# Packing the input weights and the sample recurrent states on the host so that each is moved by whole-tile DMAs

A Trainium2 kernel in raw Bass, reviewed for correctness before it was run.

## The reference

~~~python
import jax, jax.numpy as jnp
from jax import lax
import numpy as np
D_MODEL = 1024
BATCH = 1
SEQ = 2048
DEPTH = 1
DEC_BATCH = 8
DEC_SEQ = 4
PAST_LEN = 16384
PAGE_SIZE = 128
D_MIX = D_MODEL
GROUP_W = D_MIX // 4
N_HEADS = 4
HEAD_K = GROUP_W // N_HEADS
HEAD_V = GROUP_W // N_HEADS
GLA_RANK = 16
GATE_NORM = 16.0
CONV_W = 3
POOL_WINDOWS = (2, 4, 8, 16)
POOL_GROUP = GROUP_W // len(POOL_WINDOWS)
POOL_BUF = max(POOL_WINDOWS) - 1
N_META = 16
CHUNK = 16
EPS = 1e-6
COLS = (('a_q', GROUP_W), ('a_k', GROUP_W), ('a_v', GROUP_W), ('a_lr', GLA_RANK), ('a_z', GROUP_W),
        ('b_b', GROUP_W), ('b_c', GROUP_W), ('b_v', GROUP_W), ('b_z', GROUP_W),
        ('c_q', GROUP_W), ('c_f', GROUP_W), ('c_i', GROUP_W), ('c_z', GROUP_W),
        ('d_v', GROUP_W), ('d_z', GROUP_W))
D_IN = sum(w for _, w in COLS)
kernel_name = 'hymba_gla_conv_hgrn2_pool_step'
F32 = jnp.float32
def _split_cols(p):
    out = {}
    off = 0
    for name, w in COLS:
        out[name] = p[..., off:off + w]
        off += w
    return out
def _rmsnorm(x, g):
    xf = x.astype(F32)
    y = xf * lax.rsqrt(jnp.mean(xf * xf, axis=-1, keepdims=True) + EPS)
    return (y * g.astype(F32)).astype(x.dtype)
def _head_rmsnorm(o, g):
    bsz, T, H, Dh = o.shape
    of = o.astype(F32)
    y = of * lax.rsqrt(jnp.mean(of * of, axis=-1, keepdims=True) + EPS)
    return (y.reshape(bsz, T, H * Dh) * g.astype(F32)).astype(o.dtype)
def _lower_bounds(gamma):
    p = jax.nn.softmax(gamma.astype(F32), axis=0)
    c = jnp.cumsum(p, axis=0)
    return c - c[0:1]
def _chunked_gated_linear(q, k, v, log_a, s0):
    bsz, T, H, DK = q.shape
    DV = v.shape[-1]
    C = min(CHUNK, T)
    n = -(-T // C)
    pad = n * C - T
    def blocks(a):
        a = jnp.pad(a.astype(F32), ((0, 0), (0, pad), (0, 0), (0, 0)))
        return a.reshape(bsz, n, C, H, a.shape[-1]).transpose(1, 0, 3, 2, 4)
    causal = jnp.tril(jnp.ones((C, C), dtype=bool))[None, None, :, :, None]
    def step(S, blk):
        qc, kc, vc, gc = blk
        b = jnp.cumsum(gc, axis=2)
        decay = jnp.exp(jnp.where(causal, b[:, :, :, None, :] - b[:, :, None, :, :], -jnp.inf))
        scores = jnp.einsum('bhtd,bhsd,bhtsd->bhts', qc, kc, decay)
        o = (jnp.einsum('bhts,bhsv->bhtv', scores, vc)
             + jnp.einsum('bhtd,bhdv->bhtv', qc * jnp.exp(b), S))
        b_last = b[:, :, -1, :]
        S = (jnp.exp(b_last)[..., None] * S
             + jnp.einsum('bhsd,bhsv->bhdv', kc * jnp.exp(b_last[:, :, None, :] - b), vc))
        return S, o
    S, o = lax.scan(step, s0.astype(F32), (blocks(q), blocks(k), blocks(v), blocks(log_a)))
    o = o.transpose(1, 0, 3, 2, 4).reshape(bsz, n * C, H, DV)[:, :T]
    return o.astype(v.dtype), S.astype(s0.dtype)
def _layer(x, l, s_gla, s_conv, s_hgrn, s_pool, pos0, lb,
           norm_pre, norm_post, w_in, gla_w_a2, gla_b_a, gla_norm, conv_w,
           hgrn_norm, pool_w, pool_scale, w_out):
    bsz, T, _ = x.shape
    dt = x.dtype
    h = _rmsnorm(x, norm_pre[l])
    c = _split_cols(h @ w_in[l])
    def heads(a):
        return a.reshape(bsz, T, N_HEADS, -1)
    q_a = c['a_q'] * HEAD_K ** -0.5
    log_a = jax.nn.log_sigmoid((c['a_lr'] @ gla_w_a2[l] + gla_b_a[l]).astype(F32)) / GATE_NORM
    o_a, s_gla_new = _chunked_gated_linear(heads(q_a), heads(c['a_k']), heads(c['a_v']), heads(log_a), s_gla)
    o_a = (_head_rmsnorm(o_a, gla_norm[l]) * jax.nn.silu(c['a_z'])).astype(dt)
    u_b = c['b_c'] * c['b_v']
    ext_b = jnp.concatenate([s_conv.astype(u_b.dtype), u_b], axis=1)
    conv = sum(ext_b[:, j:j + T] * conv_w[l, j] for j in range(CONV_W))
    o_b = (c['b_b'] * conv * jax.nn.silu(c['b_z'])).astype(dt)
    s_conv_new = ext_b[:, T:]
    fx = c['c_f'].astype(F32)
    lb_l = lb[l]
    log_f = jnp.logaddexp(jnp.log(lb_l), jnp.log1p(-lb_l) + jax.nn.log_sigmoid(fx))
    k_c = (1.0 - lb_l) * jax.nn.sigmoid(-fx)
    q_c = jax.nn.silu(c['c_q']) * HEAD_K ** -0.5
    o_c, s_hgrn_new = _chunked_gated_linear(heads(q_c), heads(k_c), heads(c['c_i']), heads(log_f), s_hgrn)
    o_c = (_head_rmsnorm(o_c, hgrn_norm[l]) * jax.nn.silu(c['c_z'])).astype(dt)
    u_d = c['d_v']
    ext_d = jnp.concatenate([s_pool.astype(u_d.dtype), u_d], axis=1)
    cs = jnp.pad(jnp.cumsum(ext_d.astype(F32), axis=1), ((0, 0), (1, 0), (0, 0)))
    pos = pos0 + jnp.arange(T)
    hi = POOL_BUF + 1
    groups = []
    for g, w in enumerate(POOL_WINDOWS):
        sl = slice(g * POOL_GROUP, (g + 1) * POOL_GROUP)
        win = cs[:, hi:hi + T, sl] - cs[:, hi - w:hi - w + T, sl]
        cnt = jnp.minimum(pos + 1, w).astype(F32)[None, :, None]
        groups.append(win / cnt - u_d[..., sl].astype(F32))
    pooled = jnp.stack(groups, axis=2)
    o_d = jnp.einsum('btgc,gcd->btgd', pooled, pool_w[l].astype(F32)).reshape(bsz, T, GROUP_W)
    o_d = (o_d * pool_scale[l] * jax.nn.silu(c['d_z'])).astype(dt)
    s_pool_new = ext_d[:, T:]
    mix = jnp.concatenate([o_a, o_b, o_c, o_d], axis=-1)
    x = x + _rmsnorm(mix @ w_out[l], norm_post[l])
    return x, s_gla_new, s_conv_new, s_hgrn_new, s_pool_new
def setup_inputs(seed: int = 0) -> dict:
    key = jax.random.key(seed)
    ks = jax.random.split(key, 19)
    def nrm(k, shape, scale):
        return jax.random.normal(k, shape, jnp.float32) * scale
    return {
        'x_prompt': nrm(ks[0], (BATCH, SEQ, D_MODEL), 1.0),
        'x_sample': nrm(ks[1], (DEC_BATCH, DEC_SEQ, D_MODEL), 1.0),
        'state_gla': nrm(ks[2], (DEPTH, DEC_BATCH, N_HEADS, HEAD_K, HEAD_V), 0.5),
        'state_conv': nrm(ks[3], (DEPTH, DEC_BATCH, CONV_W - 1, GROUP_W), 1.0),
        'state_hgrn': nrm(ks[4], (DEPTH, DEC_BATCH, N_HEADS, HEAD_K, HEAD_V), 0.5),
        'state_pool': nrm(ks[5], (DEPTH, DEC_BATCH, POOL_BUF, GROUP_W), 1.0),
        'meta_tokens': nrm(ks[6], (N_META, D_MODEL), 1.0),
        'norm_pre': 1.0 + nrm(ks[7], (DEPTH, D_MODEL), 0.1),
        'norm_post': 1.0 + nrm(ks[8], (DEPTH, D_MODEL), 0.1),
        'w_in': nrm(ks[9], (DEPTH, D_MODEL, D_IN), D_MODEL ** -0.5),
        'gla_w_a2': nrm(ks[10], (DEPTH, GLA_RANK, GROUP_W), GLA_RANK ** -0.5),
        'gla_b_a': nrm(ks[11], (DEPTH, GROUP_W), 0.1),
        'gla_norm': 1.0 + nrm(ks[12], (DEPTH, GROUP_W), 0.1),
        'conv_w': nrm(ks[13], (DEPTH, CONV_W, GROUP_W), CONV_W ** -0.5),
        'hgrn_gamma': nrm(ks[14], (DEPTH, GROUP_W), 1.0),
        'hgrn_norm': 1.0 + nrm(ks[15], (DEPTH, GROUP_W), 0.1),
        'pool_w': nrm(ks[16], (DEPTH, len(POOL_WINDOWS), POOL_GROUP, POOL_GROUP), POOL_GROUP ** -0.5),
        'pool_scale': 1.0 + nrm(ks[17], (DEPTH, GROUP_W), 0.1),
        'w_out': nrm(ks[18], (DEPTH, D_MIX, D_MODEL), D_MIX ** -0.5),
    }
def reference(x_prompt, x_sample, state_gla, state_conv, state_hgrn, state_pool,
              meta_tokens, norm_pre, norm_post, w_in, gla_w_a2, gla_b_a, gla_norm,
              conv_w, hgrn_gamma, hgrn_norm, pool_w, pool_scale, w_out):
    lb = _lower_bounds(hgrn_gamma)
    weights = (norm_pre, norm_post, w_in, gla_w_a2, gla_b_a, gla_norm, conv_w,
               hgrn_norm, pool_w, pool_scale, w_out)
    bp = x_prompt.shape[0]
    dt = x_prompt.dtype
    meta = jnp.broadcast_to(meta_tokens.astype(dt)[None], (bp, N_META, D_MODEL))
    hp = jnp.concatenate([meta, x_prompt], axis=1)
    hs = x_sample
    z_rec = jnp.zeros((bp, N_HEADS, HEAD_K, HEAD_V), dt)
    z_conv = jnp.zeros((bp, CONV_W - 1, GROUP_W), dt)
    z_pool = jnp.zeros((bp, POOL_BUF, GROUP_W), dt)
    pg, pc, ph, pp = [], [], [], []
    sg, sc, sh, sp = [], [], [], []
    for l in range(DEPTH):
        hp, a, b, c, d = _layer(hp, l, z_rec, z_conv, z_rec, z_pool, 0, lb, *weights)
        pg.append(a); pc.append(b); ph.append(c); pp.append(d)
        hs, a, b, c, d = _layer(hs, l, state_gla[l], state_conv[l], state_hgrn[l], state_pool[l],
                                PAST_LEN, lb, *weights)
        sg.append(a); sc.append(b); sh.append(c); sp.append(d)
    y_prompt = hp[:, N_META:]
    return (y_prompt, hs, jnp.stack(pg), jnp.stack(pc), jnp.stack(ph), jnp.stack(pp),
            jnp.stack(sg), jnp.stack(sc), jnp.stack(sh), jnp.stack(sp))
_drawn_inputs = setup_inputs
def setup_inputs(seed=0):
    import zlib
    import numpy as np
    out = dict(_drawn_inputs(seed))
    spreads = {}
    factors = {}
    for name, (base, spread) in spreads.items():
        noise = np.random.default_rng([zlib.crc32(name.encode()), seed]).standard_normal(out[name].shape)
        drawn = base * np.exp(spread * noise) if base else spread * noise
        out[name] = __import__('jax').numpy.asarray(drawn.astype(out[name].dtype))
    for name, factor in factors.items():
        out[name] = (out[name] * factor).astype(out[name].dtype)
    return out
~~~

## The kernel before

This version passed the check below.

Parts that the change does not touch are left out, as marked.

~~~python
from contextlib import ExitStack
import concourse.bass as bass
from concourse import mybir
F32 = mybir.dt.float32
F16 = mybir.dt.float16
BF16 = mybir.dt.bfloat16
U8 = mybir.dt.uint8
ACT = mybir.ActivationFunctionType
ALU = mybir.AluOpType
D = 1024
KD = D // 128
GW = 256
NCF, NCU = 319, 1024
HK = 64
RANK = 16
LRG = 3
LRP = 2 * RANK * LRG
SEQ = 2048
META = 16
DB, DS = 8, 4
T0 = META + DB * DS
TT = 256
CH = 128
NT = SEQ // TT
POOLB = 15
EPS = 1e-6
SH = 16.0
SW = 256.0
CS = 1.0 / (SH * SW)
OS = 1.0 / SW
LEVELS = (64, 32, 16, 8, 4, 2, 1)
DIAG = len(LEVELS)
SCALE = (1.0 / 16.0, 1.0)
COL = dict(a_q=0, a_k=256, a_v=512, a_lr=768, a_z=784, b_b=1040, b_c=1296, b_v=1552, b_z=1808,
           c_q=2064, c_f=2320, c_i=2576, c_z=2832, d_v=3088, d_z=3344)
ORDER = ("a_q", "a_k", "c_q", "c_f", "a_v", "c_i", "d_v", "d_z", "a_z", "c_z", "b_b", "b_c", "b_v", "b_z")
AT = {g: n * GW for n, g in enumerate(ORDER)}
NU = 2 * len(ORDER)
NSTAGE = 8
GATES = (("D", "A", "C", "B"), ("D", "A", "B", "C"))
def place(i, g):
    return GATES[min(i, 1)].index(g)
READER = dict(tin=("tcp", 1), lr=("lr", 1), la=("lls", 1), c_f=("zf", 1), c_q=("cqe", 1), a_q=("q", 1), a_k=("k", 1),
# ... lines 44 to 65 left out
SECTION = dict(A=0, B=2, C=4, D=6)
FILLS = fill_order()
FILL = {f: n for n, f in enumerate(FILLS)}
LB0 = 2 + META + DB * (2 + DS)
LD0 = 32 + DB * (POOLB + DS)
SIGNALS = dict(
# ... lines 72 to 85 left out
FIRST = dict(yst=16, ssx=1, rln=1, rs=1, xn=1, xt=2, hhi=2, hlo=2, vi=1, gs=16, ge=8, gm=16, sc=20, am=20,
# ... lines 87 to 104 left out
def program(nc, a, outs):
    ctx = ExitStack()
    with ctx:
        def sb(name, shape, dt=F32):
            return ctx.enter_context(nc.sbuf_tensor(name, shape, dt))
        def ps(name, cols=512):
            return ctx.enter_context(nc.psum_tensor(name, [128, cols], F32))
# ... lines 112 to 120 left out
        XIN = sb("xin", [128, D])
        XRES = sb("xres", [128, D])
        gpost = sb("gpost", [128, D])
        G = [sb(f"G{n}", [128, 2, TT]) for n in range(3)]
        A = [sb(f"A{n}", [128, 4, CH]) for n in range(2)]
        VI = sb("VI", [128, 2, 2 * GW])
        S = [[sb(f"S{br}{n}", [128, 2, HK]) for n in range(2)] for br in range(2)]
        Q = [sb(f"Q{br}", [128, 2, TT]) for br in range(2)]
        K = [sb(f"K{br}", [128, 2, TT]) for br in range(2)]
        B = [sb(f"B{br}", [128, 2, TT]) for br in range(2)]
# ... lines 131 to 143 left out
        V_G, V_PS, V_CW = 0, 2, 3
# ... lines 145 to 151 left out
        SC = [ps("sc0"), ps("sc1")]
# ... lines 153 to 158 left out
        SS = [t[:, :].bitcast(F32).rearrange("p (b j v) -> p b j v", b=DB, j=2) for t in (m_hi, m_lo)]
        KTS = [H_hi[0][:, 512 * (br + 1):512 * (br + 2)].bitcast(F32).rearrange("p (j n) -> p j n", j=2)
# ... lines 161 to 165 left out
        wo_stage = [t[:, 512 * n:512 * n + 512] for t in (XRES, gpost) for n in range(2)]
        def small(t, lo):
            return t[:, lo:lo + 2 * T0].rearrange("p (j t) -> p j t", j=2)
        VI0 = gpost[0:T0, 0:512].rearrange("p (c n) -> p c n", c=1)
        Q0, K0, B0 = [small(gpost, n) for n in (512, 704)], [small(gpost, n) for n in (608, 800)], [small(gpost, 896)]
        TB = gpost[:, 992:1024].rearrange("p (j b w) -> p j b w", j=2, b=DB)
# ... lines 172 to 174 left out
        TD = spare[:, 288:528].rearrange("p (j b w) -> p j b w", j=2, b=DB)
# ... lines 176 to 219 left out
        s = {n: ctx.enter_context(nc.semaphore("s_" + n)) for n in SIGNALS}
        s0 = {n: ctx.enter_context(nc.semaphore("f_" + n)) for n in OWN0}
        s["pj"] = ctx.enter_context(nc.semaphore("s_pj"))
        once = {n: ctx.enter_context(nc.semaphore("o_" + n)) for n in (
# ... lines 224 to 226 left out
        for n in range(NSTAGE):
            once["wld%d" % n] = ctx.enter_context(nc.semaphore("o_wld%d" % n))
        for n in range(4):
            once["wold%d" % n] = ctx.enter_context(nc.semaphore("o_wold%d" % n))
# ... lines 231 to 254 left out
        dve, act, pool, pe = nc.vector, nc.scalar, nc.gpsimd, nc.tensor
        def half(t, hh):
            return t[64 * hh:64 * hh + 64]
        def seqs(t, at_, n, w, lo, hi):
            return t[:, :, at_:at_ + n * w].rearrange("p j (b w) -> p j b w", w=w)[:, :, :, lo:hi]
        def split(t, i, lv):
            h = LEVELS[lv]
# ... lines 262 to 268 left out
        def _(sp):
            def load_x(i, c):
                if i == 0:
                    sp.dma_start(XRES[0:META, :], a["meta_tokens"]).then_inc(sem("xin", i), 16)
                    sp.dma_start(XRES[META:T0, :], a["x_sample"].rearrange("b t d -> (b t) d")).then_inc(sem("xin", i), 16)
                    return
                if c == 0 and i > 1:
# ... lines 276 to 278 left out
                if c == 0 and i == 2:
                    sp.wait_ge(once["su"], 4)
                sp.dma_start(XIN[:, :], a["x_prompt"][(i - 1) * TT + c * CH:(i - 1) * TT + c * CH + CH, :]
                             ).then_inc(sem("xin", i), 16)
            def load_res(i, c):
                if i == 0:
                    sp.wait_ge(once["wolo"], 2 * KD)
                    sp.dma_start(XRES[0:META, :], a["meta_tokens"]).then_inc(sem("xre", i), 16)
                    sp.dma_start(XRES[META:T0, :], a["x_sample"].rearrange("b t d -> (b t) d")).then_inc(sem("xre", i), 16)
                    return
                sp.wait_ge(*at("yst", i, 16 * c))
                sp.dma_start(XRES[:, :], a["x_prompt"][(i - 1) * TT + c * CH:(i - 1) * TT + c * CH + CH, :]
                             ).then_inc(sem("xre", i), 16)
            def store_y(i, c):
                sp.wait_ge(*at("yo", i, c + 1))
                if i == 0:
                    sp.dma_start(outs["y_sample"].rearrange("b t d -> (b t) d"), XRES[META:T0, :]).then_inc(sem("yst", i), 16)
                    return
                sp.dma_start(outs["y_prompt"][(i - 1) * TT + c * CH:(i - 1) * TT + c * CH + CH, :], XRES[:, :]
                             ).then_inc(sem("yst", i), 16)
            w_src = a["w_in"].rearrange("(k p) n -> p k n", p=128)
            def unit(u):
                g, k = u // 4, 2 * (u % 4)
                if u >= NSTAGE:
                    sp.wait_ge(once["whi"], 2 * (u - NSTAGE + 1))
                    sp.wait_ge(once["wlo"], 2 * (u - NSTAGE + 1))
                lo, hi = COL[ORDER[2 * g]], COL[ORDER[2 * g + 1]]
                if hi == lo + GW:
                    sp.dma_start(stage[u % NSTAGE], w_src[:, k:k + 2, lo:lo + 2 * GW]).then_inc(once["wld%d" % (u % NSTAGE)], 32)
                else:
                    sp.dma_start(stage[u % NSTAGE][:, :, 0:GW], w_src[:, k:k + 2, lo:lo + GW]
                                 ).then_inc(once["wld%d" % (u % NSTAGE)], 16)
                    sp.dma_start(stage[u % NSTAGE][:, :, GW:2 * GW], w_src[:, k:k + 2, hi:hi + GW]
                                 ).then_inc(once["wld%d" % (u % NSTAGE)], 16)
            load_x(0, 0)
            sp.dma_start(cf32[:, :], a["c_f32"]).then_inc(once["cf32"], 16)
            sp.dma_start(lr_stage, w_src[:, :, COL["a_lr"]:COL["a_lr"] + RANK]).then_inc(once["lrw"], 16)
            load_x(1, 0)
            for u in range(0, 2):
                unit(u)
            sp.dma_start(a2[:, :], a["a2"]).then_inc(once["a2"], 16)
            sp.dma_start(cu8[:, :], a["c_u8"]).then_inc(once["cu8"], 16)
            for u in range(2, 4):
                unit(u)
            sp.dma_start(tin[0:DB * POOLB, 0:GW], a["state_pool"].rearrange("b t c -> (b t) c")).then_inc(once["tin"], 16)
            sp.dma_start(tin[0:DB * 2, GW:2 * GW], a["state_conv"].rearrange("b t c -> (b t) c")).then_inc(once["tin"], 16)
            load_x(1, 1)
            for u in range(4, NSTAGE):
                unit(u)
            for br, name in enumerate(("state_gla", "state_hgrn")):
                for hh in range(2):
                    for j in range(2):
                        sp.dma_start(half(SS[br], hh)[:, :, j, :], a[name][:, 2 * j + hh, :, :].rearrange("b k v -> k b v")
                                     ).then_inc(once["smp"], 16)
            sp.dma_start(pw[:, :, :], a["c_pw"]).then_inc(once["pw"], 16)
            for u in range(NSTAGE, NU):
                unit(u)
            sp.dma_start(outs["pool_sample"][:, 0:POOLB - DS, :], a["state_pool"][:, DS:POOLB, :]).then_inc(once["sout"], 16)
            sp.wait_ge(*at("tlc", 0, 1))
            sp.dma_start(outs["conv_sample"].rearrange("b t c -> (b t) c"), tails_at(0)[0:DB * 2, 0:GW]).then_inc(once["sout"], 16)
            sp.dma_start(outs["pool_sample"][:, POOLB - DS:POOLB, :], tails_at(0)[0:DB * DS, GW:2 * GW]).then_inc(once["sout"], 16)
            load_x(2, 0)
            sp.wait_ge(once["sv"], 4)
            for br, name in enumerate(("gla_sample", "hgrn_sample")):
                for hh in range(2):
                    for j in range(2):
                        sp.dma_start(outs[name][:, 2 * j + hh, :, :].rearrange("b k v -> k b v"), half(SS[br], hh)[:, :, j, :]
                                     ).then_inc(once["svout"], 16)
            for u in range(2 * KD):
                n, k, col = u % 4, u // 2, 512 * (u % 2)
                if u == 0:
                    sp.wait_ge(once["sout"], 16 * 3)
                    sp.wait_ge(*at("mlo", 0, 4))
                if u >= 4:
                    sp.wait_ge(once["wohi"], u - 3)
                    sp.wait_ge(once["wolo"], u - 3)
                sp.dma_start(wo_stage[n], a["w_out"][128 * k:128 * k + 128, col:col + 512]).then_inc(once["wold%d" % n], 16)
            load_res(0, 0)
            sp.dma_start(gpost[:, :], a["norm_post"].unsqueeze(0).broadcast_to([128, D])).then_inc(once["gp"], 16)
            store_y(0, 0)
            load_x(2, 1)
# ... lines 360 to 369 left out
            sp.wait_ge(*at("xt", NT, 4))
            sp.dma_start(XIN[:, :], a["x_prompt"][SEQ - CH:SEQ, :]).then_inc(once["xlast"], 16)
            sp.wait_ge(*at("tlc", NT, 1))
            sp.dma_start(outs["conv_prompt"], tails_at(NT)[0:2, 0:GW]).then_inc(once["fin"], 16)
            sp.dma_start(outs["pool_prompt"], tails_at(NT)[0:POOLB, GW:2 * GW]).then_inc(once["fin"], 16)
            sp.wait_ge(*at("st", NT, 4))
            for br, name in enumerate(("gla_prompt", "hgrn_prompt")):
                for hh in range(2):
                    for j in range(2):
                        sp.dma_start(outs[name][2 * j + hh, :, :], half(S[br][0], hh)[:, j, :]).then_inc(once["fin"], 16)
            for c in range(2):
                for n in range(2):
                    sp.wait_ge(once["ylast"], 2 * c + n + 1)
                    sp.dma_start(outs["y_prompt"][(NT - 1) * TT + c * CH:(NT - 1) * TT + c * CH + CH, 512 * n:512 * n + 512],
                                 (XRES, XIN)[c][:, 512 * n:512 * n + 512]).then_inc(sem("yst", NT), 16)
            sp.wait_ge(*at("yst", 0, 16))
            sp.wait_ge(*at("yst", NT, 64))
            sp.wait_ge(once["sout"], 16 * 3)
            sp.wait_ge(once["svout"], 16 * 8)
            sp.wait_ge(once["fin"], 16 * 10)
        def level_parts(i, br, lv):
            h = LEVELS[lv]
            pre = (slice(None),) * (3 if i == 0 else 2)
            L, R = pre + (slice(0, h),), pre + (slice(h, 2 * h),)
            Gv, Bv, Qv, Kv = (split(x, i, lv)[0] for x in (g_of(i, br, lv), b_of(i, br), q_of(i, br), k_of(i, br)))
# ... lines 395 to 441 left out
        def key_product(i, br):
            T, NC, C = dims(i)
# ... lines 444 to 545 left out
        def proj(i, name, js=(0, 1)):
            T, NC, C = dims(i)
# ... lines 548 to 562 left out
        def values_proj(i, c, parts=(0, 1)):
            T, NC, C = dims(i)
# ... lines 565 to 579 left out
        def low_rank(i):
            T, NC, C = dims(i)
# ... lines 582 to 593 left out
        def log_alpha(i):
            T, NC, C = dims(i)
# ... lines 596 to 604 left out
        def transpose_x(i, c):
            T, NC, C = dims(i)
# ... lines 607 to 618 left out
        def scores(i, br, lv):
            T, NC, C = dims(i)
# ... lines 621 to 625 left out
            for c in range(NC):
                for j in range(2):
                    for hh in range(2):
                        if lv < DIAG:
# ... lines 630 to 638 left out
                            L = half(g, hh)[:, j, 0:w]
                            if i:
                                for u in range(2):
                                    L = half(g, hh)[:, j, c * CH + 64 * u:c * CH + 64 * u + 64]
                                    R = L.rearrange("p (b w) -> p b w", w=2 * h)[:, :, h:2 * h]
# ... lines 644 to 649 left out
                            R = L.rearrange("p (b w) -> p b w", w=2 * h)[:, :, h:2 * h]
# ... lines 651 to 653 left out
                        else:
                            col = (2 * c + j) * 128
                            m = pe.matmul(SC[hh][0:C, col:col + C], half(k_of(i, br), hh)[:, j, c * CH:c * CH + C],
                                          half(q_of(i, br), hh)[:, j, c * CH:c * CH + C], start=True, stop=True)
                        if c == NC - 1 and j == 1:
                            m.then_inc(sem("sc", i), 1)
        def transpose_keys(i, br):
            T, NC, C = dims(i)
# ... lines 662 to 669 left out
        def updates(i, br):
            T, NC, C = dims(i)
            n = META if i == 0 else CH
            KT = keys_of(i, br, n)
            pe.wait_ge(*at("kte", i, br + 1))
            pe.wait_ge(*at("vi", i, NC))
            for c in range(NC):
                for j in range(2):
                    for hh in range(2):
                        v = GW * br + 128 * j + 64 * hh
                        m = pe.matmul(half(M1, hh)[:, 64 * (2 * c + j):64 * (2 * c + j) + 64],
                                      KT[:, 2 * c + j, 64 * hh:64 * hh + 64], vi_of(i)[0:n, c, v:v + 64], start=True, stop=True)
            m.then_inc(sem("up", i), 1)
        def attend(i, br):
            T, NC, C = dims(i)
# ... lines 685 to 688 left out
            for c in range(NC):
                for j in range(2):
                    for hh in range(2):
                        v = GW * br + 128 * j + 64 * hh
                        m = pe.matmul(half(M0, hh)[:, j * TT + c * CH:j * TT + c * CH + C], vi_of(i)[0:C, c, v:v + 64],
                                      a_of(i, hh)[0:C, 2 * c + j, 0:C], start=(c == 0 and j == 0), stop=False, skip_group_check=True)
            m.then_inc(sem("va", i), 1)
        def recall(i, br):
            T, NC, C = dims(i)
            pe.wait_ge(*at("qt", i, br + 1))
            if i == 0:
                pe.wait_ge(*at("va", i, br + 1))
                pe.wait_ge(once["smp"], 16 * 8)
                for j in range(2):
                    for b in range(DB):
                        t = META + DS * b
                        for hh in range(2):
                            m = pe.matmul(half(M0, hh)[:, j * TT + t:j * TT + t + DS], half(SS[br], hh)[:, b, j, :],
                                          half(Q0[br], hh)[:, j, t:t + DS], start=False, stop=True, skip_group_check=True)
                m.then_inc(sem("o", i), 1)
                return
            for c in range(NC):
                pe.wait_ge(*at("st", i, 2 * br + c))
                for j in range(2):
                    for hh in range(2):
                        m = pe.matmul(half(M0, hh)[:, j * TT + c * CH:j * TT + c * CH + C], half(S[br][c], hh)[:, j, :],
                                      half(Q[br], hh)[:, j, c * CH:c * CH + C], start=False, stop=True, skip_group_check=True)
                m.then_inc(sem("o", i), 1)
        def pool_product(i):
            T, NC, C = dims(i)
# ... lines 719 to 723 left out
            for j in range(2):
                if i == 0:
                    pe.matmul(b[:, j * T:j * T + META], pw[:, j, :], X3[:, j, POOLB:POOLB + META], start=True, stop=True)
                    m = pe.matmul(b[:, j * T + META:j * T + T0].rearrange("p (b w) -> p b w", w=DS), pw[:, j, :],
                                  seqs(X3, 32, DB, POOLB + DS, POOLB, POOLB + DS)[:, j], start=True, stop=True)
                else:
                    m = pe.matmul(b[:, j * T:j * T + T], pw[:, j, :], X3[:, j, POOLB:POOLB + T], start=True, stop=True)
            m.then_inc(s["pj"], 1)
        def head_sums(i, br):
            T, NC, C = dims(i)
# ... lines 734 to 738 left out
        def out_product(i, c, n):
            T, NC, C = dims(i)
            hi, lo = m_of(i)
            if n == 0:
                pe.wait_ge(*at("mlo", i, 4))
                if i == 0:
                    pe.wait_ge(once["wohi"], 2 * KD)
                    pe.wait_ge(once["wolo"], 2 * KD)
                    pe.wait_ge(once["sv"], 4)
                elif c == 1:
                    pe.wait_ge(*at("yo", i, 1))
                else:
                    pe.wait_ge(*at("hlo", i + 1, 4))
            for p, (x, w) in enumerate(((hi, wo_hi), (hi, wo_lo), (lo, wo_hi))):
                for k in range(KD):
                    m = pe.matmul(op[0:C, 512 * n:512 * n + 512], x[:, k, c * CH:c * CH + C],
                                  w[:, k, 512 * n:512 * n + 512], start=(p == 0 and k == 0), stop=(p == 2 and k == KD - 1))
# ... lines 756 to 988 left out
        def evac(i, name, out, sem, k, scale=CS):
            T, NC, C = dims(i)
            act.wait_ge(*filled(i, name))
            act.activation(out[:, :, 0:T], pair(bank(i, name), T), ACT.Copy, scale=scale).then_inc(*give(act, sem, i, k))
        def upper(u):
            g, k = u // 4, 2 * (u % 4)
            act.wait_ge(once["wld%d" % (u % NSTAGE)], 32 * (u // NSTAGE + 1))
            for n in range(2):
                act.activation(w_hi[:, k + n, 2 * GW * g:2 * GW * (g + 1)], stage[u % NSTAGE][:, n, :], ACT.Copy,
                               scale=gs[:, k + n:k + n + 1]).then_inc(*give1(act, "whi"))
        def w_out_upper(u):
            n, k, col = u % 4, u // 2, 512 * (u % 2)
            act.wait_ge(once["wold%d" % n], 16 * (u // 4 + 1))
            act.activation(wo_hi[:, k, col:col + 512], wo_stage[n], ACT.Copy, scale=SW).then_inc(*give1(act, "wohi"))
        def x_norm(i, c):
            T, NC, C = dims(i)
# ... lines 1005 to 1016 left out
        def x_hi(i, c):
            T, NC, C = dims(i)
# ... lines 1019 to 1028 left out
        def low_rank_out(i):
            T, NC, C = dims(i)
# ... lines 1031 to 1036 left out
        def alpha_log(i):
            T, NC, C = dims(i)
            E = k_of(i, 0)[:, :, 0:T]
# ... lines 1040 to 1047 left out
        def forget_log(i):
            T, NC, C = dims(i)
            E = q_of(i, 1)[:, :, 0:T]
# ... lines 1051 to 1054 left out
        def forget_key(i):
            T, NC, C = dims(i)
# ... lines 1057 to 1059 left out
        def query_log(i):
            T, NC, C = dims(i)
            E = e_of(i)[:, :, 0:T]
# ... lines 1063 to 1066 left out
        def query_sigmoid(i):
            T, NC, C = dims(i)
            E = e_of(i)[:, :, 0:T]
# ... lines 1070 to 1078 left out
        def values_out(i, c):
            T, NC, C = dims(i)
# ... lines 1081 to 1090 left out
        def decays(i, br):
            T, NC, C = dims(i)
# ... lines 1093 to 1107 left out
        def key_decays(i, br):
            T, NC, C = dims(i)
# ... lines 1110 to 1112 left out
        def keys_out(i, br):
            T, NC, C = dims(i)
# ... lines 1115 to 1120 left out
        def pooling_values(i):
            T, NC, C = dims(i)
            P = pair(bank(i, "d_v"), T)
            act.wait_ge(*filled(i, "d_v"))
            if i:
                act.wait_ge(*at("mg", i - 1, 4))
                act.activation(X1[:, :, POOLB:POOLB + T], P, ACT.Copy, scale=CS).then_inc(*give(act, "ud", i, 1))
                return
            act.wait_ge(once["wlr"], 2)
            act.activation(X1[:, :, POOLB:POOLB + META], P[:, :, 0:META], ACT.Copy, scale=CS).then_inc(*give1(act, "act"))
            for j in range(2):
                m = act.activation(seqs(X1, 32, DB, POOLB + DS, POOLB, POOLB + DS)[:, j],
                                   P[:, j, META:T0].rearrange("p (b w) -> p b w", w=DS), ACT.Copy, scale=CS)
            m.then_inc(*give(act, "ud", i, 1))
        def square(i, br):
            T, NC, C = dims(i)
# ... lines 1137 to 1143 left out
        def inv_rms(i, br):
            T, NC, C = dims(i)
            act.wait_ge(*at("ns", i, br + 1))
            X = x_of(i, "AC"[br])[:, :, 0:T]
            act.activation(X, M1[:, :].rearrange("p (j t) -> p j t", j=2)[:, :, 0:T], ACT.Ln,
                           scale=1.0 / HK, bias=cst[:, 0:1]).then_inc(*give(act, "nl", i, br + 1))
            act.wait_ge(*own(act))
            act.activation(X, X, ACT.Exp, scale=-0.5).then_inc(*give(act, "nr", i, br + 1))
# ... lines 1152 to 1163 left out
        def gate_log(i, g):
            T, NC, C = dims(i)
# ... lines 1166 to 1170 left out
        def gate_sigmoid(i, g):
            T, NC, C = dims(i)
            n, E = place(i, g), e_of(i)[:, :, 0:T]
            act.wait_ge(*at("zls", i, n + 1))
            act.activation(E, E, ACT.Exp).then_inc(*give(act, "zsg", i, n + 1))
        def mix_hi(i, g):
            T, NC, C = dims(i)
            n, k = place(i, g), SECTION[g]
            act.wait_ge(*at("mg", i, n + 1))
            if n == 0 and i == 1:
                act.wait_ge(once["svout"], 16 * 8)
            elif n == 0 and i:
                act.wait_ge(*at("yp", i - 1, 4))
            act.activation(m_of(i)[0][:, k:k + 2, :], x_of(i, g)[:, :, 0:T], ACT.Copy).then_inc(*give(act, "mhi", i, n + 1))
        def conv_gate(i):
            act.wait_ge(*at("mlo", i, 1))
            evac(i, "b_c", X4, "bc", 1)
        def y_norm(i, c):
            T, NC, C = dims(i)
# ... lines 1190 to 1220 left out
        def tails_store(i):
# ... lines 1222 to 1224 left out
            b, t = bank(i, "tails"), tails_at(i)
            for n, rows in ((0, DB * 2 if i == 0 else 2), (1, DB * DS if i == 0 else POOLB)):
                m = act.activation(t[0:rows, GW * n:GW * n + GW], b[0:rows, GW * n:GW * n + GW], ACT.Copy)
            m.then_inc(*give(act, "tlc", i, 1))
        def tails_copy():
            act.wait_ge(*filled(0, "tin"))
            b = bank(0, "tin")
            for j in range(2):
                act.activation(TD[:, j, :, :], b[:, 128 * j:128 * j + DB * POOLB].rearrange("p (b w) -> p b w", b=DB), ACT.Copy)
                m = act.activation(TB[:, j, :, :], b[:, GW + 128 * j:GW + 128 * j + DB * 2].rearrange("p (b w) -> p b w", b=DB),
                                   ACT.Copy)
            m.then_inc(*give(act, "tcp", 0, 1))
        @block.scalar
        def _(_act):
            act.preload_act_table_set("natural_log_exp_and_others")
            act.wait_ge(once["cst"], 1)
            act.wait_ge(once["wlr"], 1)
            act.activation(w_lr[:, :, 0:RANK], lr_stage, ACT.Copy).then_inc(*give1(act, "wlrh"))
            x_norm(0, 0)
            x_norm(1, 0)
# ... lines 1245 to 1479 left out
        def x_scale(i, c):
            T, NC, C = dims(i)
            dve.wait_ge(*at("rs", i, c + 1))
            X = xin_of(i)[0:C, :]
            dve.tensor_scalar(X, X, rms_of(i, c), SH, ALU.mult, ALU.mult).then_inc(*give(dve, "xn", i, c + 1))
        def x_lo(i, c):
            T, NC, C = dims(i)
            hi, lo = h_of(i)
            for n in range(2):
                dve.wait_ge(*at("hhi", i, 2 * c + n + 1))
                dve.tensor_tensor(lo[:, 4 * n:4 * n + 4, c * CH:c * CH + C],
                                  op[:, 512 * n:512 * n + 512].rearrange("p (k t) -> p k t", k=4)[:, :, 0:C],
                                  hi[:, 4 * n:4 * n + 4, c * CH:c * CH + C], ALU.subtract).then_inc(*give(dve, "hlo", i, 2 * c + n + 1))
        def alpha_sum(i):
            T, NC, C = dims(i)
            E = k_of(i, 0)[:, :, 0:T]
# ... lines 1496 to 1498 left out
        def running_sum(i, br, t):
            T, NC, C = dims(i)
# ... lines 1501 to 1510 left out
        def forget_in(i):
            T, NC, C = dims(i)
# ... lines 1513 to 1521 left out
        def forget_sum(i):
            T, NC, C = dims(i)
# ... lines 1524 to 1529 left out
        def query_in(i):
            T, NC, C = dims(i)
# ... lines 1532 to 1539 left out
        def query_min(i):
            T, NC, C = dims(i)
# ... lines 1542 to 1544 left out
        def query_silu(i):
            T, NC, C = dims(i)
            z, E = q_of(i, 1)[:, :, 0:T], e_of(i)[:, :, 0:T]
            dve.wait_ge(*at("qsg", i, 1))
            dve.scalar_tensor_tensor(z, z, HK ** -0.5, E, ALU.mult, ALU.mult).then_inc(*give(dve, "qc", i, 1))
        def copy_scores(i, br, lv):
            T, NC, C = dims(i)
# ... lines 1552 to 1580 left out
        def query_decay(i, br):
            T, NC, C = dims(i)
# ... lines 1583 to 1587 left out
        def states(i, br, c):
            T, NC, C = dims(i)
# ... lines 1590 to 1610 left out
        def sample_add(n):
# ... lines 1612 to 1615 left out
            dve.tensor_tensor(Sv, Sv, op[:, 512 * (n % 2):512 * (n % 2) + 512].rearrange("p (b v) -> p b v", b=DB),
                              ALU.add).then_inc(*give1(dve, "sv"))
        def pooling(i):
            T, NC, C = dims(i)
            L = LD0 if i == 0 else T + POOLB
            dve.wait_ge(*own(dve))
            if i == 0:
                dve.wait_ge(*at("tcp", 0, 1))
                dve.memset(X1[:, :, 0:POOLB], 0.0).then_inc(*give1(dve, "dve"))
                dve.memset(X1[:, :, POOLB + META:32], 0.0).then_inc(*give1(dve, "dve"))
                for j in range(2):
                    m = dve.tensor_copy(seqs(X1, 32, DB, POOLB + DS, 0, POOLB)[:, j], TD[:, j, :, :])
                m.then_inc(*give(dve, "hz", i, 1))
            else:
                dve.tensor_copy(X1[:, :, 0:POOLB], tailD[:, :, :]).then_inc(*give(dve, "hz", i, 1))
            dve.wait_ge(*at("ud", i, 1))
            if i:
                dve.wait_ge(*at("kh", i, 1))
            dve.wait_ge(*own(dve))
            dve.tensor_tensor(X3[:, :, 1:L], X1[:, :, 1:L], X1[:, :, 0:L - 1], ALU.add).then_inc(*give(dve, "wn", i, 1))
            dve.wait_ge(*own(dve))
            dve.tensor_tensor(X4[:, :, 3:L], X3[:, :, 3:L], X3[:, :, 1:L - 2], ALU.add).then_inc(*give(dve, "wn", i, 2))
            dve.wait_ge(*own(dve))
            dve.tensor_tensor(X3[:, 1, 7:L], X4[:, 1, 7:L], X4[:, 1, 3:L - 4], ALU.add).then_inc(*give(dve, "wn", i, 3))
            dve.wait_ge(*own(dve))
            dve.tensor_tensor(X4[:, 1, 15:L], X3[:, 1, 15:L], X3[:, 1, 7:L - 8], ALU.add).then_inc(*give(dve, "wn", i, 4))
            dve.wait_ge(*own(dve))
            for n, (hh, j, src, w) in enumerate(((0, 0, X3, 2), (1, 0, X4, 4), (0, 1, X3, 8), (1, 1, X4, 16))):
                out, win, u = half(X3, hh)[:, j, 15:L], half(src, hh)[:, j, 15:L], half(X1, hh)[:, j, 15:L]
                if i == 0:
                    m = META + 1
                    dve.tensor_tensor(out[:, 0:m], win[:, 0:m], half(rcnt, hh)[:, j, :], ALU.mult).then_inc(*give1(dve, "pd0"))
                    dve.wait_ge(*own(dve))
                    dve.tensor_tensor(out[:, 0:m], out[:, 0:m], u[:, 0:m], ALU.subtract).then_inc(*give1(dve, "dve"))
# ... lines 1650 to 1662 left out
        def pool_out(i):
            T, NC, C = dims(i)
# ... lines 1665 to 1669 left out
        def convolution(i):
            T, NC, C = dims(i)
            L = LB0 if i == 0 else T + 2
            P = pair(bank(i, "b_v"), T)
# ... lines 1674 to 1705 left out
        def conv_out(i):
            T, NC, C = dims(i)
            P = pair(bank(i, "b_b"), T)
# ... lines 1709 to 1720 left out
        def normalise(i, br):
            T, NC, C = dims(i)
            dve.wait_ge(*at("nr", i, br + 1))
            for j in range(2):
                X = x_of(i, "AC"[br])[:, j, 0:T]
                m = dve.scalar_tensor_tensor(X, M0[:, j * TT:j * TT + T], vec[:, V_G + br, j:j + 1], X, ALU.mult, ALU.mult)
            m.then_inc(*give(dve, "on", i, br + 1))
        def gate_abs(i, g):
            T, NC, C = dims(i)
# ... lines 1730 to 1739 left out
        def gate_min(i, g):
            T, NC, C = dims(i)
# ... lines 1742 to 1744 left out
        def gate(i, g):
            T, NC, C = dims(i)
# ... lines 1747 to 1752 left out
        def mix_lo(i, g):
            T, NC, C = dims(i)
# ... lines 1755 to 1759 left out
        def y_out(i, c):
            T, NC, C = dims(i)
# ... lines 1762 to 1767 left out
            dve.wait_ge(*own(dve))
            dve.tensor_tensor(XRES[0:C, :], op[0:C, :], XRES[0:C, :], ALU.add).then_inc(*give(dve, "yo", i, c + 1))
        def last_out(c):
            R = XIN if c else XRES
# ... lines 1772 to 1776 left out
            for n in range(2):
                b, cols = (SC[n][:, :] if c else op[:, 512 * n:512 * n + 512]), slice(512 * n, 512 * n + 512)
                dve.scalar_tensor_tensor(b, b, sy[:, c:c + 1], gpost[:, cols], ALU.mult, ALU.mult).then_inc(*give1(dve, "dve"))
                dve.wait_ge(*own(dve))
                dve.tensor_tensor(R[:, cols], b, R[:, cols], ALU.add).then_inc(*give1(dve, "ylast"))
        def scale_norm():
            dve.wait_ge(once["gp"], 16)
            dve.tensor_scalar(gpost[:, :], gpost[:, :], OS, None, ALU.mult).then_inc(*give1(dve, "gs"))
        @block.vector
        def _(_dve):
            dve.memset(cst[:, 0:1], EPS).then_inc(*give1(dve, "cst"))
            dve.wait_ge(once["cf32"], 16)
            dve.tensor_scalar(gs, gs, SW, None, ALU.mult).then_inc(*give1(dve, "gs"))
            dve.wait_ge(once["lrw"], 16)
            dve.wait_ge(*own(dve))
            dve.tensor_tensor(lr_stage, lr_stage, gs.unsqueeze(2).broadcast_to([128, KD, RANK]), ALU.mult
                              ).then_inc(*give1(dve, "wlr"))
            dve.wait_ge(once["wlrh"], 1)
            dve.wait_ge(*own(dve))
            dve.tensor_tensor(w_lr[:, :, RANK:2 * RANK], lr_stage, w_lr[:, :, 0:RANK], ALU.subtract).then_inc(*give1(dve, "wlr"))
            x_scale(0, 0)
            x_scale(1, 0)
# ... lines 1799 to 2006 left out
            gate_abs(NT, "C")
            gate_min(NT, "C")
            gate(NT, "C")
            mix_lo(NT, "C")
            last_out(0)
            last_out(1)
_INS = ("x_prompt", "x_sample", "state_gla", "state_conv", "state_hgrn", "state_pool", "meta_tokens", "norm_post", "w_in", "w_out")
_OUTS = (("y_prompt", (SEQ, D), (1, SEQ, D)), ("y_sample", (DB, DS, D), (DB, DS, D)),
         ("gla_prompt", (4, HK, HK), (1, 1, 4, HK, HK)), ("conv_prompt", (2, GW), (1, 1, 2, GW)),
         ("hgrn_prompt", (4, HK, HK), (1, 1, 4, HK, HK)), ("pool_prompt", (POOLB, GW), (1, 1, POOLB, GW)),
         ("gla_sample", (DB, 4, HK, HK), (1, DB, 4, HK, HK)), ("conv_sample", (DB, 2, GW), (1, DB, 2, GW)),
         ("hgrn_sample", (DB, 4, HK, HK), (1, DB, 4, HK, HK)), ("pool_sample", (DB, POOLB, GW), (1, DB, POOLB, GW)))
def constants():
    import numpy as np
    p = np.arange(128)
    heads = (p[:, None] // HK == p[None, :] // HK)
    def level_mask(h, n):
        t = np.arange(n).reshape(-1, 2 * h)[:, h:].reshape(-1)
        q = np.arange(n)[:, None]
        return (q // (2 * h) == t // (2 * h)) & (q % (2 * h) < h)
    masks = np.zeros((128, 7 * 64), np.uint8)
    for lv, h in enumerate(LEVELS):
        masks[:, 64 * lv:64 * lv + 64] = level_mask(h, CH)
    masks0 = np.zeros((T0, 4 * 24 + T0), np.uint8)
    for n, h in enumerate(LEVELS[3:]):
        m = META if h >= 4 else T0
        masks0[:m, 24 * n:24 * n + m // 2] = level_mask(h, m)
    masks0[:, 96:] = np.eye(T0)
    keep = np.ones((128, TT), np.uint8)
    keep[:, ::CH] = 0
    keep0 = np.ones((128, T0), np.uint8)
    keep0[:, 0] = 0
    keep0[:, META::DS] = 0
    rcnt = np.zeros((128, 2, META + 1), np.float32)
    for g, w in enumerate((2, 4, 8, 16)):
        r = rcnt[64 * (g % 2):64 * (g % 2) + 64, g // 2]
        r[:] = 1.0 / w
        r[:, :META] = (1.0 / np.minimum(np.arange(META) + 1, w)).astype(np.float32)
    seqm = np.zeros((T0, DB + 1), np.float32)
    seqm[:META, 0] = 1
    for b in range(DB):
        seqm[META + DS * b:META + DS * b + DS, b + 1] = 1
    u8 = np.zeros((128, NCU), np.uint8)
    u8[:, 0:448], u8[:, 448:576], u8[:, 576:832], u8[:, 832:880] = masks, np.eye(CH), keep, keep0
    u8[:T0, 880:1024] = masks0
    return np.eye(128), heads, rcnt.reshape(128, -1), seqm, u8
def kernel(**inputs):
    import numpy as np
    import concourse.bacc as bacc
    from concourse.bass_utils import run_bass_kernel_spmd
    nc = bacc.Bacc("TRN2", target_bir_lowering=False, num_devices=1, dynamic_dma_scratch_size=1024)
    arrays, aps = {}, {}
    def add(name, x):
        arrays["in_" + name] = x
        aps[name] = nc.dram_tensor("in_" + name, x.shape, mybir.dt.from_np(x.dtype), kind="ExternalInput").ap()
    for name in _INS:
        x = np.ascontiguousarray(inputs[name])
        if name not in ("x_sample", "meta_tokens"):
            x = x[0]
        add(name, x)
    ident, heads, rcnt, seqm, u8 = constants()
    rows = [np.asarray(inputs[name])[0].reshape(-1, GW) for name in ("gla_norm", "hgrn_norm", "pool_scale", "conv_w")]
    f32 = np.zeros((128, NCF), np.float32)
    f32[:, 0:128], f32[:, 128:256] = ident, heads
    f32[:, 256:264] = np.asarray(inputs["norm_pre"])[0].reshape(KD, 128).T
    f32[:, 264:276] = np.concatenate(rows).reshape(6, 2, 128).transpose(2, 0, 1).reshape(128, 12)
    f32[:, 276:310] = rcnt
    f32[:T0, 310:319] = seqm
    add("c_f32", f32)
    add("c_u8", u8)
    pw = np.zeros((128, 2, 128), np.float32)
    for g, w in enumerate(np.asarray(inputs["pool_w"])[0]):
        pw[64 * (g % 2):64 * (g % 2) + 64, g // 2, 64 * (g % 2):64 * (g % 2) + 64] = w
    add("c_pw", pw)
    rank = np.asarray(inputs["gla_w_a2"])[0]
    add("a2", np.ascontiguousarray(np.concatenate([rank] * (2 * LRG) + [np.asarray(inputs["gla_b_a"])])))
    outs = {name: nc.dram_tensor("out_" + name, shape, F32, kind="ExternalOutput").ap() for name, shape, _ in _OUTS}
    program(nc, aps, outs)
    r = run_bass_kernel_spmd(nc, [arrays], core_ids=[0]).results[0]
    return tuple(r["out_" + name].reshape(full) for name, _, full in _OUTS)
~~~

## The change

The kernel used to gather `w_in` column blocks and per-head state slices from DRAM with many strided DMAs. The host now lays `w_in` out as 28 staging units of 128 rows by 1024 columns, packs the low-rank columns separately, and stores the two sample states in the partition order of the SBUF tiles. Each unit and each state becomes one DMA with long contiguous rows. The sample states leave the chip in the same packed form and are unpacked on the host, and the semaphore counts follow the smaller number of DMAs.

~~~diff
--- before.py
+++ after.py
@@ -295,25 +295,17 @@
                     sp.dma_start(outs["y_sample"].rearrange("b t d -> (b t) d"), XRES[META:T0, :]).then_inc(sem("yst", i), 16)
                     return
                 sp.dma_start(outs["y_prompt"][(i - 1) * TT + c * CH:(i - 1) * TT + c * CH + CH, :], XRES[:, :]
                              ).then_inc(sem("yst", i), 16)
-            w_src = a["w_in"].rearrange("(k p) n -> p k n", p=128)
             def unit(u):
-                g, k = u // 4, 2 * (u % 4)
                 if u >= NSTAGE:
                     sp.wait_ge(once["whi"], 2 * (u - NSTAGE + 1))
                     sp.wait_ge(once["wlo"], 2 * (u - NSTAGE + 1))
-                lo, hi = COL[ORDER[2 * g]], COL[ORDER[2 * g + 1]]
-                if hi == lo + GW:
-                    sp.dma_start(stage[u % NSTAGE], w_src[:, k:k + 2, lo:lo + 2 * GW]).then_inc(once["wld%d" % (u % NSTAGE)], 32)
-                else:
-                    sp.dma_start(stage[u % NSTAGE][:, :, 0:GW], w_src[:, k:k + 2, lo:lo + GW]
-                                 ).then_inc(once["wld%d" % (u % NSTAGE)], 16)
-                    sp.dma_start(stage[u % NSTAGE][:, :, GW:2 * GW], w_src[:, k:k + 2, hi:hi + GW]
-                                 ).then_inc(once["wld%d" % (u % NSTAGE)], 16)
+                sp.dma_start(stage[u % NSTAGE], a["w_units"][u].rearrange("p (k n) -> p k n", k=2)
+                             ).then_inc(once["wld%d" % (u % NSTAGE)], 16)
             load_x(0, 0)
             sp.dma_start(cf32[:, :], a["c_f32"]).then_inc(once["cf32"], 16)
-            sp.dma_start(lr_stage, w_src[:, :, COL["a_lr"]:COL["a_lr"] + RANK]).then_inc(once["lrw"], 16)
+            sp.dma_start(lr_stage, a["w_lr"].rearrange("p (k n) -> p k n", k=KD)).then_inc(once["lrw"], 16)
             load_x(1, 0)
             for u in range(0, 2):
                 unit(u)
             sp.dma_start(a2[:, :], a["a2"]).then_inc(once["a2"], 16)
@@ -325,12 +317,9 @@
             load_x(1, 1)
             for u in range(4, NSTAGE):
                 unit(u)
             for br, name in enumerate(("state_gla", "state_hgrn")):
-                for hh in range(2):
-                    for j in range(2):
-                        sp.dma_start(half(SS[br], hh)[:, :, j, :], a[name][:, 2 * j + hh, :, :].rearrange("b k v -> k b v")
-                                     ).then_inc(once["smp"], 16)
+                sp.dma_start(SS[br], a[name].rearrange("p (b j v) -> p b j v", b=DB, j=2)).then_inc(once["smp"], 16)
             sp.dma_start(pw[:, :, :], a["c_pw"]).then_inc(once["pw"], 16)
             for u in range(NSTAGE, NU):
                 unit(u)
             sp.dma_start(outs["pool_sample"][:, 0:POOLB - DS, :], a["state_pool"][:, DS:POOLB, :]).then_inc(once["sout"], 16)
@@ -339,12 +328,9 @@
             sp.dma_start(outs["pool_sample"][:, POOLB - DS:POOLB, :], tails_at(0)[0:DB * DS, GW:2 * GW]).then_inc(once["sout"], 16)
             load_x(2, 0)
             sp.wait_ge(once["sv"], 4)
             for br, name in enumerate(("gla_sample", "hgrn_sample")):
-                for hh in range(2):
-                    for j in range(2):
-                        sp.dma_start(outs[name][:, 2 * j + hh, :, :].rearrange("b k v -> k b v"), half(SS[br], hh)[:, :, j, :]
-                                     ).then_inc(once["svout"], 16)
+                sp.dma_start(outs[name].rearrange("p (b j v) -> p b j v", b=DB, j=2), SS[br]).then_inc(once["svout"], 16)
             for u in range(2 * KD):
                 n, k, col = u % 4, u // 2, 512 * (u % 2)
                 if u == 0:
                     sp.wait_ge(once["sout"], 16 * 3)
@@ -384,9 +370,9 @@
                                  (XRES, XIN)[c][:, 512 * n:512 * n + 512]).then_inc(sem("yst", NT), 16)
             sp.wait_ge(*at("yst", 0, 16))
             sp.wait_ge(*at("yst", NT, 64))
             sp.wait_ge(once["sout"], 16 * 3)
-            sp.wait_ge(once["svout"], 16 * 8)
+            sp.wait_ge(once["svout"], 16 * 2)
             sp.wait_ge(once["fin"], 16 * 10)
         def level_parts(i, br, lv):
             h = LEVELS[lv]
             pre = (slice(None),) * (3 if i == 0 else 2)
@@ -697,9 +683,9 @@
             T, NC, C = dims(i)
             pe.wait_ge(*at("qt", i, br + 1))
             if i == 0:
                 pe.wait_ge(*at("va", i, br + 1))
-                pe.wait_ge(once["smp"], 16 * 8)
+                pe.wait_ge(once["smp"], 16 * 2)
                 for j in range(2):
                     for b in range(DB):
                         t = META + DS * b
                         for hh in range(2):
@@ -991,9 +977,9 @@
             act.wait_ge(*filled(i, name))
             act.activation(out[:, :, 0:T], pair(bank(i, name), T), ACT.Copy, scale=scale).then_inc(*give(act, sem, i, k))
         def upper(u):
             g, k = u // 4, 2 * (u % 4)
-            act.wait_ge(once["wld%d" % (u % NSTAGE)], 32 * (u // NSTAGE + 1))
+            act.wait_ge(once["wld%d" % (u % NSTAGE)], 16 * (u // NSTAGE + 1))
             for n in range(2):
                 act.activation(w_hi[:, k + n, 2 * GW * g:2 * GW * (g + 1)], stage[u % NSTAGE][:, n, :], ACT.Copy,
                                scale=gs[:, k + n:k + n + 1]).then_inc(*give1(act, "whi"))
         def w_out_upper(u):
@@ -1177,9 +1163,9 @@
             T, NC, C = dims(i)
             n, k = place(i, g), SECTION[g]
             act.wait_ge(*at("mg", i, n + 1))
             if n == 0 and i == 1:
-                act.wait_ge(once["svout"], 16 * 8)
+                act.wait_ge(once["svout"], 16 * 2)
             elif n == 0 and i:
                 act.wait_ge(*at("yp", i - 1, 4))
             act.activation(m_of(i)[0][:, k:k + 2, :], x_of(i, g)[:, :, 0:T], ACT.Copy).then_inc(*give(act, "mhi", i, n + 1))
         def conv_gate(i):
@@ -2009,14 +1995,14 @@
             gate(NT, "C")
             mix_lo(NT, "C")
             last_out(0)
             last_out(1)
-_INS = ("x_prompt", "x_sample", "state_gla", "state_conv", "state_hgrn", "state_pool", "meta_tokens", "norm_post", "w_in", "w_out")
+_INS = ("x_prompt", "x_sample", "state_conv", "state_pool", "meta_tokens", "norm_post", "w_out")
 _OUTS = (("y_prompt", (SEQ, D), (1, SEQ, D)), ("y_sample", (DB, DS, D), (DB, DS, D)),
          ("gla_prompt", (4, HK, HK), (1, 1, 4, HK, HK)), ("conv_prompt", (2, GW), (1, 1, 2, GW)),
          ("hgrn_prompt", (4, HK, HK), (1, 1, 4, HK, HK)), ("pool_prompt", (POOLB, GW), (1, 1, POOLB, GW)),
-         ("gla_sample", (DB, 4, HK, HK), (1, DB, 4, HK, HK)), ("conv_sample", (DB, 2, GW), (1, DB, 2, GW)),
-         ("hgrn_sample", (DB, 4, HK, HK), (1, DB, 4, HK, HK)), ("pool_sample", (DB, POOLB, GW), (1, DB, POOLB, GW)))
+         ("gla_sample", (128, DB * 2 * HK), (1, DB, 4, HK, HK)), ("conv_sample", (DB, 2, GW), (1, DB, 2, GW)),
+         ("hgrn_sample", (128, DB * 2 * HK), (1, DB, 4, HK, HK)), ("pool_sample", (DB, POOLB, GW), (1, DB, POOLB, GW)))
 def constants():
     import numpy as np
     p = np.arange(128)
     heads = (p[:, None] // HK == p[None, :] // HK)
@@ -2063,8 +2049,17 @@
         x = np.ascontiguousarray(inputs[name])
         if name not in ("x_sample", "meta_tokens"):
             x = x[0]
         add(name, x)
+    w = np.asarray(inputs["w_in"])[0].reshape(KD, 128, -1)
+    cols = [w[:, :, COL[name]:COL[name] + GW] for name in ORDER]
+    pairs = [np.concatenate(cols[2 * g:2 * g + 2], axis=2) for g in range(NU // 4)]
+    add("w_units", np.stack([np.ascontiguousarray(pairs[u // 4][2 * (u % 4):2 * (u % 4) + 2].transpose(1, 0, 2)).reshape(128, -1)
+                             for u in range(NU)]))
+    add("w_lr", np.ascontiguousarray(w[:, :, COL["a_lr"]:COL["a_lr"] + RANK].transpose(1, 0, 2)).reshape(128, -1))
+    for name in ("state_gla", "state_hgrn"):
+        s = np.asarray(inputs[name])[0].reshape(DB, 2, 2, HK, HK).transpose(2, 3, 0, 1, 4)
+        add(name, np.ascontiguousarray(s).reshape(128, -1))
     ident, heads, rcnt, seqm, u8 = constants()
     rows = [np.asarray(inputs[name])[0].reshape(-1, GW) for name in ("gla_norm", "hgrn_norm", "pool_scale", "conv_w")]
     f32 = np.zeros((128, NCF), np.float32)
     f32[:, 0:128], f32[:, 128:256] = ident, heads
@@ -2082,5 +2077,7 @@
     add("a2", np.ascontiguousarray(np.concatenate([rank] * (2 * LRG) + [np.asarray(inputs["gla_b_a"])])))
     outs = {name: nc.dram_tensor("out_" + name, shape, F32, kind="ExternalOutput").ap() for name, shape, _ in _OUTS}
     program(nc, aps, outs)
     r = run_bass_kernel_spmd(nc, [arrays], core_ids=[0]).results[0]
+    for name in ("out_gla_sample", "out_hgrn_sample"):
+        r[name] = r[name].reshape(2, HK, DB, 2, HK).transpose(2, 3, 0, 1, 4)
     return tuple(r["out_" + name].reshape(full) for name, _, full in _OUTS)
~~~

## The check

The check is the build for the chip, then a run in the instruction-level simulator with its race detector on. The run must end, and the outputs must be finite and agree with the reference within bounds. The ways it can end:

A. it passes
B. a data race: two accesses to the same memory (SBUF, PSUM or DRAM) that nothing orders, a PSUM bank conflict among them
C. a semaphore race: a wait that different increments can meet, or an increment or clear that is not ordered with a wait and can change what the wait sees
D. deadlock or hang: instructions wait on each other for ever, whether the build finds the cycle, the simulator stops, or the run times out
E. NaN or inf turns up in an output or on the way
F. wrong values: finite, but they differ from the reference by more than the check allows
G. a read of memory that was never written or still holds another tile's data, or an access out of bounds
H. the build refuses the kernel: no space, an operand or instruction that the hardware rules do not allow, or a check of the builder such as low-precision accumulation
I. the chip stops the program with an error

## The review, before the run

**Staging counts (`wld0`–`wld7`).** Each unit now adds 16 to its slot's semaphore. `upper` waits for `16 * (u // NSTAGE + 1)`.
- With NU = 28 and NSTAGE = 8, slots 0–3 receive four loads (64) and slots 4–7 receive three (48). The largest waits are 64 and 48.
- Two loads of one slot cannot be in flight together. Unit u waits for `whi` and `wlo` at `2 * (u - NSTAGE + 1)`, so the previous occupant has been consumed, and its `wld` wait passed, before the next load is issued. No increment of a later load can satisfy an earlier wait.

**Staging layout.** `w` is `w_in` reshaped to (8, 128, n), the same row split as the removed `(k p) n`.
- `pairs[g]` is (8, 128, 512) and joins `ORDER[2g]` and `ORDER[2g+1]` in the old order.
- Unit u takes k = 2(u % 4) and k+1, moves p to the front, and becomes (128, 1024). The device view `p (k n) -> p k n` with k=2 is (128, 2, 512), the shape of `stage`.
- `upper` still writes `w_hi[:, k + n, 512g : 512g+512]` from `stage[:, n, :]`.
- NU // 4 = 7 pairs cover all 14 groups.

**Low-rank columns.** `w_lr` is (128, 8·16) in (p, k, n) order, which matches `lr_stage`. The `lrw` wait of 16 still matches one DMA.

**State loads (`smp`).** There were eight DMAs and there are now two, so the total is 32. `recall` waits for `16 * 2`, the full total, so partial completion of both cannot satisfy it.
- The host reshape is (b, j, hh, k, v), with head = 2j + hh. The transpose (2, 3, 0, 1, 4) gives p = 64·hh + k and free order (b, j, v).
- That equals the old `half(SS[br], hh)[:, :, j, :]` loaded from head `2 * j + hh`. All 1024 fp32 columns of all 128 partitions are written, so nothing is left unwritten.

**State stores (`svout`).** Both DMAs follow `sp.wait_ge(once["sv"], 4)`, which covers all four `sample_add` results. The total is 32.
- `mix_hi` at i = 1, the reuse of the memory that `SS` aliases (`m_hi`, `m_lo`), waits for `16 * 2`. The closing wait of the sync program has the same count. No waiting for 128 remains in the lines shown.
- The output shape is (128, 1024). The host reshapes it to (hh, k, b, j, v), transposes to (b, j, hh, k, v), and reshapes to (1, 8, 4, 64, 64). This is the exact inverse of the packing.

**Ordering on the queue.** Apart from the adjusted counts, no wait was removed or moved. The state loads are still issued after unit 7, into the same bytes as before. Their ordering against other users of the aliased memory is unchanged.

**Builder rules.** The state DMAs now have four-dimensional access patterns, but b, j and v are contiguous on both sides and collapse to one row of 4 KiB. Partitions come from dim 0 alone. The Trainium skill's DMA page limits HWDGE to 65,535 descriptors per engine; these transfers use 128 long rows and stay far below that.

**Host names.** `w_in`, `state_gla` and `state_hgrn` leave `_INS`. The two states are added again under their old names, and `w_src` is gone along with its visible uses. Later reuse of `w` and `name` is harmless. Assigning `r[name]` needs a mutable result, which a plain dict is.

**Numerics.** The same fp32 values reach the same SBUF places, so the arithmetic does not change.

**Least trusted place.** The code that makes `w_lo` from `stage` is not shown. A wait there for 32 per load on a `wld` semaphore would hang, as would an unseen wait for 128 on `smp`. That code needs `w_hi`, so it would naturally wait on `whi`. The rewrite of `SS` must already follow `recall`.

A 92%, B 1%, C 1%, D 3%, E 0.5%, F 1%, G 0.5%, H 1%, I 0%.

Forecast: A

## The result

The version passed the check. It also gave the right result on a Trainium2 chip.

## Which parts matter

Each of these was run through the same check:

- the change without its part at lines 329 to 346 (from `for hh in range(2):`) of the kernel before: was refused by the build ("IndexError: too many indices for AP: access pattern is 2-dimensional, but 4 were indexed /   line 2085, in kernel: program(nc, aps, outs) /   line 268, in program: @block.sync")
- the change without its part at lines 388 to 701 (from `sp.wait_ge(once["svout"], 16 * 8)`) of the kernel before: deadlocked ("DeadlockException: Deadlock detected! / simulate(): machine quiescent with 45 timeline(s) still parked — deadlock: /   core 0 I-11584: parked on SemWait { wait: SyncWait { sync_type: semaphore, id: 149, ant_name: Some("s_o"), wait_mode: sem_ge_imm, wait_value: Some(1), wait_reg: None }, receive_overhead_ns: 8 }")

## Why

The change holds because three things move together: the host layout, the device view of it, and every count of DMA increments.

**Layout and view of the states.** The host turns each state into (128, 1024) with rows hh·64 + k and columns (b, j, v). The device reads it as `a[name].rearrange("p (b j v) -> p b j v", b=DB, j=2)`, the same shape as `SS[br]`. With head = 2j + hh, this puts each value where the old slice `half(SS[br], hh)[:, :, j, :]` put it.

The run without the part at lines 329 to 346 kept the old four-index loops against the new array. The build refused it: "access pattern is 2-dimensional, but 4 were indexed". That slip is loud. A host transpose with j and hh exchanged would keep every shape and give wrong values (not run).

**Count on the state loads.** Two DMAs of 16 give 32, and `recall` waits `16 * 2`. By its count alone, a wait of 16 could be met with both transfers only part landed (not run). The opposite slip was run, within the part at lines 388 to 701. That part holds two waits: the closing `svout` wait of the sync program and the `smp` wait in `recall`.
- In code order the sync program issues the state loads after unit 7, and they bring `smp` to 32. No other increment of `smp` is printed.
- On the PE, `pe.wait_ge(once["smp"], 16 * 8)` stands before `m.then_inc(sem("o", i), 1)`. The PE would stay at trip 0's wait, and that increment would never come.
- The simulator reported a waiter parked on `s_o` for value 1. That fits, since `recall` is the printed place that raises `o`.
- The closing wait for 128 on `svout` could not be met by 32 either, so that run does not test the two waits apart.

**Count on the state stores.** Both stores follow `sp.wait_ge(once["sv"], 4)`. `mix_hi` at i = 1 waits `16 * 2`, the full total, before it writes `m_of(i)[0]`. That this is the memory `SS` aliases is inferred, since `m_of` is not printed. Left at 128 it would hang the scalar engine (not run).

**Weight staging.** Each load adds 16, and `upper` waits `16 * (u // NSTAGE + 1)`. Slots 0 to 3 end at 64 and slots 4 to 7 at 48, equal to their largest waits. A slot is loaded again only after `whi` and `wlo` reach `2 * (u - NSTAGE + 1)`, so increments of two loads do not mix. Had `upper` kept 32, it would have waited on slot 0 at 16, while the reload that would raise it waits for `upper` (not run).

**Staging layout.** The transpose (1, 0, 2) gives (p, k, n), and the device splits with `k=2`. `w_lr` has the same order with `k=KD`. Leaving out either transpose would keep the sizes and mix rows (not run).

**Not settled.** The deadlock report prints one of 45 parked timelines and names no engine. Tying its `s_o` to trip 0 rests on helpers not printed. No run isolates the weight staging, the `mix_hi` wait or the host unpacking; only the passing whole vouches for them.

## On a chip

The version also gave the right result on a Trainium2 chip, so values and termination were confirmed there as well. The skill page "DMA: Bandwidth & Descriptors" says that only a DMA's full count means its data has landed, and that two DMAs in flight on one semaphore can fill each other's count. The waits that the change rewrote ask for the sum of what has been issued on their semaphore by then. Whether the larger transfers save time on the chip is not shown.

## The review in hindsight

The forecast was right. Two steps decided it: the index derivation "the transpose (2, 3, 0, 1, 4) gives p = 64·hh + k and free order (b, j, v)", and the totals of 32, 64 and 48 set against the waits. The deadlocked run bears out the review's warning that a surviving wait for 128 on `smp` would hang; the passing run shows that the changed version holds no such wait.

Two points were asserted rather than closed. "Assigning `r[name]` needs a mutable result, which a plain dict is" assumes a result type that no printed line gives. "The rewrite of `SS` must already follow `recall`" names no line. Both came out well. The lines that make `w_lo` are left out above, and the review marked that place as its least trusted.

## What to carry to other kernels

When several DMAs on one semaphore become fewer, list every wait on that semaphore on every engine and set each to the new sum of the increments up to the last transfer it needs. A wait left above everything that will ever be added is not met, which fits the deadlocked run. When the host repacks an array, change the device's indexing in the same edit: indexing with too many indices was refused by the build here, but a permuted axis of equal size keeps every shape and has to be checked by deriving the index map. With more than one DMA in flight on a semaphore, wait for the whole sum, since a partial count does not tell which bytes have landed.
